# A change to a kernel

A Trainium2 kernel in Tile. Each change is traced through the code before it is run; then its result is given, and at the end why.

## The inputs

From the reference program:

~~~python
D_MODEL = 1024
BATCH = 1
SEQ = 256
DEPTH = 2
GRID_W = 64
CTX_LEN = 256
N_ATT_HEADS = 4
ATT_HEAD_DIM = 64
ATT_V_DIM = 2 * ATT_HEAD_DIM
QK_WIDTH = N_ATT_HEADS * 2 * ATT_HEAD_DIM
ATT_WIDTH = N_ATT_HEADS * ATT_V_DIM
CONV_WIDTH = D_MODEL // 4
CONV_WIDTH_K = 3
FOURIER_WIDTH = D_MODEL // 4
FOURIER_GROUPS = 4
FOURIER_GROUP_DIM = FOURIER_WIDTH // FOURIER_GROUPS
MIX_WIDTH = ATT_WIDTH + CONV_WIDTH + FOURIER_WIDTH
IN_WIDTH = 2 * QK_WIDTH + ATT_WIDTH + 3 * CONV_WIDTH + FOURIER_WIDTH
SPLITS = (QK_WIDTH, 2 * QK_WIDTH, 2 * QK_WIDTH + ATT_WIDTH,
          2 * QK_WIDTH + ATT_WIDTH + CONV_WIDTH,
          2 * QK_WIDTH + ATT_WIDTH + 2 * CONV_WIDTH,
          2 * QK_WIDTH + ATT_WIDTH + 3 * CONV_WIDTH)
D_FF = 4 * D_MODEL
Q_BLOCK = 128
ROPE_BASE = 10000.0
LN_EPS = 1e-5
RMS_EPS = 1e-5
DEEPNORM_ALPHA = (2 * DEPTH) ** 0.25
DEEPNORM_BETA = (8 * DEPTH) ** -0.25
EPS = 1e-6
MLA_HEADS = D_MODEL // 128
MLA_NOPE = 64
MLA_ROPE = 32
MLA_V = 64
def setup_inputs(seed=0):
    out = dict(first_inputs(seed))
    for name, value in second_inputs(seed + 1).items():
        if name != "x":
            out[name + "_2"] = value
    return out
def setup_inputs(seed=0):
    import zlib
    import numpy as np
    out = dict(_drawn_inputs(seed))
    spreads = {}
    factors = {'diff_lambda': 2.741,
     'subln_w': 8.0,
     'conv_b': 8.0,
     'ada_b_2': 2.877,
     'norm1_g_2': 4.324,
     'norm2_g_2': 3.803,
     'mla_q_norm_2': 8.0,
     'mla_w_uq_2': 2.79,
     'mla_kv_norm_2': 8.0,
     'mla_q_g_2': 8.0,
     'mla_k_g_2': 8.0,
     'cv_dw_b_2': 8.0,
     'cv_ln_g_2': 6.69,
     'cv_ln_b_2': 8.0,
     'rw_w2_2': 6.889,
     'rw_a2_2': 3.237,
     'rw_k_k_2': 5.409,
     'rw_k_a_2': 4.45,
     'rw_r_k_2': 3.6,
     'rw_gn_g_2': 8.0,
     'rw_gn_b_2': 8.0,
     'na_q_g_2': 8.0,
     'na_k_g_2': 8.0,
     'na_rpb_2': 8.0}
    for name, (base, spread) in spreads.items():
        noise = np.random.default_rng([zlib.crc32(name.encode()), seed]).standard_normal(out[name].shape)
        drawn = base * np.exp(spread * noise) if base else spread * noise
        out[name] = __import__('jax').numpy.asarray(drawn.astype(out[name].dtype))
    for name, factor in factors.items():
        out[name] = (out[name] * factor).astype(out[name].dtype)
    return out
~~~

## The kernel

This version passes the check below. Parts that the changes do not touch are left out, as marked.

~~~python
NF = 18
import math
from contextlib import ExitStack, contextmanager
import numpy as np
import concourse.bass as bass
import concourse.tile as tile
from concourse import mybir
F32 = mybir.dt.float32
F32R = mybir.dt.float32r
BF = mybir.dt.bfloat16
I32 = mybir.dt.int32
U32 = mybir.dt.uint32
AF = mybir.ActivationFunctionType
OP = mybir.AluOpType
AX = mybir.AxisListType
PSUM = bass.MemoryType.PSUM
D = 1024
# ... lines 18 to 20 left out
class Pack:
    def __init__(self):
        self.parts, self.at, self.n = [], {}, 0
    def add(self, name, a):
# ... lines 25 to 28 left out
        self.parts.append(full)
        self.n += a.shape[1]
    def array(self):
        return np.ascontiguousarray(np.concatenate(self.parts, 1))
class Packed:
    def __init__(self):
        self.parts, self.at, self.n = [], {}, 0
    def add(self, a, blocks, rows=None, where=()):
        rows = rows or a.shape[0]
        for r0 in range(0, a.shape[0], rows):
            for c0, w in blocks:
                z = a[r0:r0 + rows, c0:c0 + w].reshape(rows // 128, 128, w).transpose(1, 0, 2)
                self.at[(*where, r0, c0)] = (self.n, rows // 128, w)
                self.parts.append(z.reshape(-1))
                self.n += z.size
    def array(self):
        return np.ascontiguousarray(np.concatenate(self.parts))
# ... lines 46 to 58 left out
def lay_out(inp):
# ... lines 60 to 167 left out
    ss = -np.sin(2 * np.pi * (np.outer(tok, tok) % T) / T) / 16
    c1.add("dft_c", cs.reshape(2, 128, T).transpose(1, 0, 2).reshape(128, 512))
    c1.add("dft_s", ss.reshape(2, 128, T).transpose(1, 0, 2).reshape(128, 512))
# ... lines 171 to 196 left out
    for d, (st, inc) in enumerate((((s_ < t_), (s_ <= t_)), ((s_ > t_), (s_ >= t_)))):
        both = np.concatenate([-1.0 * st, inc], 1)
        both[64:] = np.concatenate([inc, -1.0 * st], 1)[64:]
        c3.add(f"gram{d}", np.concatenate([-1.0 * st, both], 1))
# ... lines 201 to 214 left out
class Kernel:
    def __init__(self, ctx, tc, a, cols, csts):
# ... lines 217 to 228 left out
        self.X = [None] * 4
        self.saved = self.dram.tile([2, 128, D], F32, name="saved")
# ... lines 231 to 233 left out
        self.small = ctx.enter_context(tc.tile_pool(name="small", bufs=4))
# ... lines 235 to 243 left out
    def dense(self, ring=3, slots=None, side=None):
        with ExitStack() as st:
            if slots is None:
                self.wp = st.enter_context(self.pool("wp"))
            else:
                ps = [st.enter_context(self.pool(f"ring{i}", side)) for i in range(len(slots))]
                self.slots = [ps[i] for i in slots]
            if slots is None:
                self.tmp = st.enter_context(self.pool("tmp"))
# ... lines 253 to 262 left out
    def pool(self, name, side=None):
        return self.tc.tile_pool(name=name, bufs=1, side=side, reuse_waits="tile")
    def open_x(self, tbs):
        self.xpool = ExitStack()
        p = self.xpool.enter_context(self.pool("xp", "right"))
        for tb in tbs:
            self.X[tb] = p.tile([128, D], F32, name=f"X{tb}")
# ... lines 270 to 301 left out
    def mod_split(self, h, l, src, scale, bias, which, he=None):
        nc = self.nc
        t = self.tmp.tile([128, 512], F32, name="tf", bufs=3)[:, :src.shape[1]]
# ... lines 305 to 327 left out
    def parts(self, src, le=None):
# ... lines 329 to 338 left out
    def by_features(self, src, ah, al, n, evac, halves=False, raw=None, le=None):
# ... lines 340 to 342 left out
        for part in (slice(n // 2, n), slice(0, n // 2)) if halves else (slice(0, n),):
            for f in range(0, w, 128):
                fw = min(128, w - f)
                if f not in ps:
                    ps[f] = self.psum(self.bank()), self.parts(raw[:, :, f:f + fw], le)
# ... lines 348 to 359 left out
    def by_pairs(self, src, ah, al, tbs, evac, ks=None):
        raw = self.load(src)
        kt, w = raw.shape[1], raw.shape[2]
        ws = [self.parts(raw[:, k0:min(k0 + 4, kt)]) for k0 in range(0, kt, 4)]
        for tp in tbs:
            ps = self.psum(self.bank())
            for i in range(2):
                ts = slice((tp * 2 + i) * 128, (tp * 2 + i + 1) * 128)
# ... lines 368 to 374 left out
            evac(tp, ps[:, :2 * w].rearrange("p (a b) -> p a b", a=2))
        self.fill(self.rate)
    def by_tokens(self, srcs, ah, al, tbs, evac, ks=None):
# ... lines 378 to 383 left out
        for n, (raw, k0, i) in enumerate(pairs):
            kn, w = min(2, raw.shape[1] - i), raw.shape[2]
            wh, wl = self.parts(raw[:, i:i + kn])
# ... lines 387 to 406 left out
    def rstd(self, var, eps, n=1, scale=1.0, out=None, eng=None):
        eng = eng or self.nc.vector
        s = self.small.tile([128, 32], F32, name="rstd", bufs=2)[:, :n] if out is None else out
        w = self.small.tile([128, 2, 32], F32, name="rsw", bufs=2)
        h, t = w[:, 0, :n], w[:, 1, :n]
        eng.tensor_scalar(h, var, -0.5 * scale, -0.5 * eps, OP.mult, OP.add)
        eng.tensor_scalar(s.bitcast(I32), h.bitcast(I32), -0.5, float(0x5f3759df - 2 ** 30 - 2 ** 22), OP.mult, OP.add)
        for _ in range(3):
            if n == 1:
                eng.tensor_scalar(t, s, s, h, OP.mult, OP.mult)
                eng.tensor_scalar(s, t, 1.5, s, OP.add, OP.mult)
            else:
                eng.tensor_tensor(t, s, s, OP.mult)
                eng.tensor_tensor(t, t, h, OP.mult)
                eng.scalar_tensor_tensor(s, t, 1.5, s, OP.add, OP.mult)
        return s
    def mods(self, w, l, b, cx, cc, name):
        m = dict(name=name, done=-1, limit=-1)
        m["row"] = [self.dram.tile([2, D], F32, name=f"modr{name}{i}") for i in range(2)]
        self.fillers.append((m, self.mods_steps(m, w[l], f"{b}{l}", cx, cc)))
        return m
    def mods_steps(self, m, w, b, cx, cc):
# ... lines 429 to 431 left out
        sl = self.small.tile([128, KT, 32], F32, name="sil", bufs=1)
# ... lines 433 to 437 left out
        for bank in range(3):
# ... lines 439 to 446 left out
            mr = self.small.tile([128, 512], F32, name="modrow", bufs=1)
            nc.scalar.copy(mr, ps)
            pt = self.psum()
            for s in range(4):
                self.transpose(pt[:, s * 128:(s + 1) * 128], mr[:, s * 128:(s + 1) * 128])
            v = pt.rearrange("p (s g r) -> p s g r", s=4, g=4)
            cs = slice(bank * 4, bank * 4 + 4)
            bias = self.cols[:, o + 16 * bank:o + 16 * bank + 16].rearrange("p (s g) -> p s g", s=4)
            c = m["col"][:, cs]
            nc.vector.tensor_tensor(c, v[:, :, :, 0:2], bias[:, :, :, None].to_broadcast([128, 4, 4, 2]), OP.add)
            nc.vector.tensor_scalar(m["col1"][:, cs], c, 1.0, None, OP.add)
            for sec, bk, g0 in ((0, 1, 0), (1, 2, 2)):
                if bk == bank:
                    gc = self.small.tile([128, 2, 2, 4], F32, name="gatec", bufs=1)
                    nc.vector.tensor_copy(gc, c[:, :, g0:g0 + 2].rearrange("p s g v -> p v g s"))
                    pt = self.psum()[:16, :128]
                    self.transpose(pt, gc.rearrange("p v g s -> p (v g s)"))
                    mr = self.small.tile([128, 512], F32, name="modrow", bufs=1)[:16, :128]
                    nc.scalar.copy(mr, pt)
                    nc.scalar.dma_start(m["row"][sec].rearrange("v (k f) -> (v k) f", f=128), mr)
            m["done"] = bank
            yield
    def mod_weights(self, src):
        if self.modpool:
            ws = [self.modpool() for _ in range(4)]
            for g, wt in enumerate(ws):
                self.nc.sync.dma_start(wt, src[:, g * 512:(g + 1) * 512])
            return ws
        wt = self.raw((1, 2048))[:, 0]
        self.last_load = self.nc.sync.dma_start(wt, src)
        return wt
    def fill(self, n=1):
        for _ in range(n):
            while self.fillers:
                m, steps = self.fillers[0]
                if m["name"] == "a0" and not self.between:
                    if self.nfill >= NF:
                        return
                    self.nfill += 1
                if m["done"] >= m["limit"] and m["done"] < 2:
                    return
                try:
                    next(steps)
                    break
                except StopIteration:
                    self.fillers.pop(0)
    def want(self, m, bank):
        m["limit"] = max(m["limit"], bank)
    def need(self, m, bank):
        self.want(m, bank)
        while m["done"] < bank:
            self.fill()
    def mcol(self, m, sec, kt, v, one=False):
        j = 2 * sec + kt // 4
        return m["col1" if one else "col"][:, (j // 4) * 4 + kt % 4, j % 4, v:v + 1]
    def row_in(self, src, out):
        return self.nc.scalar.dma_start(out, src[None, :].to_broadcast([out.shape[0], src.shape[0]]))
WBUFS = 4
HBUFS = 3
WIDE = ("pd", "pS", "pt", "pd", "pS")
BANKS = {"ps": 2, "pS": 2, "pt": 1, "pd": 2, "pm": 1}
AO = (0, 2, 3, 1)
WK = (6, 7, 4, 5, 0, 1, 2, 3)
WV = ((1, 0), (0,))
TB = {1: (0, 1), 2: (2, 3, 0, 1)}
FA, FW, FE = (0, 0), (1, 1), (0, 0)
BF = (4, 2, 4)
RM, LL = "pp", (0, 0, 0, 0)
NE = (0, 0, 1, 1)
class Block1(Kernel):
    def moments(self, tp):
        mv = self.small.tile([128, 2, 2], F32, name="bmv")
        for i in range(2):
            self.nc.vector.bn_aggr(mv[:, i], self.stats[2 * tp + i])
        if RM == "v2":
            r = self.rstd(mv[:, :, 1], 1e-5, 2)
            return mv, [r[:, i:i + 1] for i in range(2)]
        out = self.small.tile([128, 2], F32, name="bsd")
        es = dict(v=self.nc.vector, p=self.nc.gpsimd)
        return mv, [self.rstd(mv[:, i, 1:2], 1e-5, 1, out=out[:, i:i + 1], eng=es[RM[i]]) for i in range(2)]
    def normalize(self, tp):
        nc = self.nc
        mv, r = self.moments(tp)
        for i in range(2):
            x = self.X[2 * tp + i]
            if NE[2 * tp + i]:
                b = self.small.tile([128, 1], F32, name="bms")
                nc.gpsimd.tensor_scalar(b, mv[:, i, 0:1], -1.0, r[i], OP.mult, OP.mult)
                nc.scalar.activation(x, x, AF.Identity, scale=r[i], bias=b)
            else:
                nc.vector.tensor_scalar(x, x, mv[:, i, 0:1], r[i], OP.subtract, OP.mult)
    def last_norm(self, gb):
        nc = self.nc
        mv, r = self.moments(0)
        for i in range(2):
            nc.vector.scalar_tensor_tensor(self.X[i], self.X[i], mv[:, i, 0:1], gb[:, 0], OP.subtract, OP.mult)
        for i in range(2):
            nc.vector.scalar_tensor_tensor(self.X[i], self.X[i], r[i], gb[:, 1], OP.mult, OP.add)
    def gain_and_shift(self, tp, gb, eng):
        for i in range(2):
            x = self.X[2 * tp + i]
            eng.tensor_tensor(x, x, gb[:, 0], OP.mult)
            eng.tensor_tensor(x, x, gb[:, 1], OP.add)
    def by_kt(self, m, sec, v, one=False):
        j = 2 * sec
        b, g = j // 4, j % 4
        return m["col1" if one else "col"][:, b * 4:b * 4 + 4, g:g + 2, v].rearrange("p s g -> p g s")
    def affine(self, m, ng, sc, name):
        G = self.small.tile([128, 2, KT], F32, name=name, bufs=1)
        o, _ = self.col_at[ng]
        for v in range(2):
            self.nc.vector.tensor_tensor(G[:, v].rearrange("p (g s) -> p g s", g=2), self.by_kt(m, sc, v, True),
                                         self.cols[:, o:o + 8].rearrange("p (g s) -> p g s", g=2), OP.mult)
        return G
    def fold(self, m, sh, sc, ln):
        G, B = self.affine(m, f"{ln[0]}_g{ln[1]}", sc, "LG"), self.affine(m, f"{ln[0]}_b{ln[1]}", sc, "LB")
        for v in range(2):
            b = B[:, v].rearrange("p (g s) -> p g s", g=2)
            self.nc.vector.tensor_tensor(b, b, self.by_kt(m, sh, v), OP.add)
        return G, B
    def to_features(self, v, GB, h, l):
        G, B = GB
        vs = slice(v * 256, (v + 1) * 256)
        for k in range(0, KT, 2):
            ps = self.psum()
            for k2 in range(2):
                for i in range(2):
                    self.transpose(ps[:, k2 * 256 + i * 128:k2 * 256 + (i + 1) * 128],
                                   self.X[2 * v + i][:, (k + k2) * 128:(k + k2 + 1) * 128])
            for k2 in range(2):
                self.mod_split(h[:, k + k2, vs], l[:, k + k2, vs], ps[:, k2 * 256:(k2 + 1) * 256],
                               G[:, v, k + k2:k + k2 + 1], B[:, v, k + k2:k + k2 + 1], k2)
    def block1(self, mods):
        with self.pool("w4", "right") as self.fourth:
            self.need(mods[0], 0)
            for l in range(2):
                self.layer1(l, mods[l])
        self.fourth = None
    def layer1(self, l, m):
        nc, tc, a, tmp = self.nc, self.tc, self.a, self.tmp
        last = l == 1
        nt = 2 if last else 4
        tok, nv = nt * 128, nt // 2
        self.need(m, 0)
# ... lines 591 to 593 left out
        with ExitStack() as st:
            self.wide = "pd",
            self.mixer1(l, m, nt, st.enter_context(self.pool("att")))
        with ExitStack() as st:
# ... lines 598 to 600 left out
            self.mlp1(l, m, nt, st.enter_context(self.pool("mlp")))
    def mixer1(self, l, m, nt, at_pool):
        nc, tc, a, tmp, att = self.nc, self.tc, self.a, self.tmp, at_pool
# ... lines 604 to 611 left out
        ds_ = self.small.tile([128, 4], F32, name="dsum", bufs=1)
        nc.vector.tensor_reduce(ds_[:, 0:2], dp, AX.X, OP.add)
# ... lines 614 to 617 left out
        sub = self.small.tile([128, 1], F32, name="sub", bufs=1)
# ... lines 619 to 666 left out
        def attention(qb, kbs):
# ... lines 668 to 670 left out
            for h in range(4):
                rc = self.small.tile([128, 4], F32, name="rc")
                p = [att.tile([128, 512], F32, name="p", bufs=4) for _ in range(2)]
                for j in range(2):
# ... lines 675 to 677 left out
                    nc.vector.tensor_reduce(rc[:, j:j + 1], S[:, :nk * 128], AX.X, OP.max, negate=True)
                    nc.scalar.activation(p[j][:, :nk * 128], S[:, :nk * 128], AF.Exp, bias=rc[:, j:j + 1],
                                         accum_out=rc[:, 2 + j:3 + j])
# ... lines 681 to 693 left out
            ms = self.small.tile([128, 4], F32, name="ms")
            sq = tmp.tile([128, 512], F32, name="tf", bufs=3)
            nc.scalar.activation(sq, O, AF.Square)
            nc.vector.tensor_reduce(ms, sq.rearrange("p (h d) -> p h d", h=4), AX.X, OP.add)
            r = self.rstd(ms, 1e-5, 4, 1.0 / 128)
            o = tmp.tile([128, 512], F32, name="tf", bufs=3)
            nc.vector.tensor_tensor(o.rearrange("p (h d) -> p h d", h=4), O.rearrange("p (h d) -> p h d", h=4),
                                    r[:, :, None].to_broadcast([128, 4, 128]), OP.mult)
            pt = self.psum()
            for h in range(4):
                self.transpose(pt[:, h * 128:(h + 1) * 128], o[:, h * 128:(h + 1) * 128])
            nc.scalar.activation(mix[:, 0:4, qb * 128:(qb + 1) * 128], pt.rearrange("p (h d) -> p h d", h=4), AF.Copy,
                                 scale=sub)
        def conv(f, s, u, gb):
            ts = slice(s * T, (s + 1) * T)
            y = mix[:, 4 + f, ts]
            nc.vector.tensor_scalar(y, u[:, f, ts], self.col(f"convw{l}1", f), self.col(f"convb{l}", f), OP.mult, OP.add)
            for t, lo, hi in ((0, 1, T), (2, 0, T - 1)):
                nc.vector.scalar_tensor_tensor(y[:, lo:hi], u[:, f, s * T + lo + t - 1:s * T + hi + t - 1],
                                               self.col(f"convw{l}{t}", f), y[:, lo:hi], OP.mult, OP.add)
            nc.gpsimd.tensor_tensor(y, y, gb[:, f, ts], OP.mult)
        def fourier(f, s, fT):
            AB = att.tile([128, 2, 256], F32, name="ab", bufs=1)
            ps = self.psum()
            for i in range(2):
                self.mm(ps[:, i * 256:(i + 1) * 256], fT[:, f, s * T + i * 128:s * T + (i + 1) * 128],
                        self.c("dft_d"), True, True)
            nc.scalar.copy(AB, ps.rearrange("p (a b) -> p a b", a=2))
            ps = self.psum()
            n = 0
            for i in range(2):
                for w, nm in ((0, "dft_c"), (1, "dft_s")):
                    self.mm(ps[:, :T], AB[:, i, w * 128:(w + 1) * 128], self.c(nm)[:, i * T:(i + 1) * T], n == 0, n == 3)
                    n += 1
            nc.scalar.copy(mix[:, 6 + f, s * T:(s + 1) * T], ps[:, :T])
        def plain(c0):
            t = att.tile([128, 2, 512], F32, name="uf", bufs=2)
            self.by_features(W(c0), ahs, als, tok, lambda f, ps: nc.scalar.copy(t[:, f, :tok], ps[:, :tok]))
            return t
        def times_gc(f, ps):
            nc.vector.tensor_tensor(u[:, f, :tok], u[:, f, :tok], ps[:, :tok], OP.mult)
        order = AO if l == 0 else (0, 1)
        att_ = lambda n: attention(order[n], range(2, 4) if order[n] > 1 else range(4))
        att_(0)
        if l == 0:
            for i in range(2):
                for x, n in ((self.X[i], "x"), (self.X[2 + i], "ctx")):
                    tc.keep_in_program_order(nc.scalar.dma_start(x, a[n][i * 128:(i + 1) * 128]))
        fT = plain(2304)
        att_(1)
        for s in range(nv):
            for f in range(2):
                fourier(f, s, fT)
        if not last:
            att_(2)
        u = plain(1536)
        if not last:
            att_(3)
        self.by_features(W(2048), ahs, als, tok, times_gc)
        gb = plain(1792)
        for s in range(nv):
            for f in range(2):
                conv(f, s, u, gb)
        ah = tmp.tile([128, KT, 512], F32R, name="ah", bufs=1)
        al = tmp.tile([128, KT, 512], F32R, name="al", bufs=1)
        ahs, als = [ah[:, k] for k in range(KT)], [al[:, k] for k in range(KT)]
        for v in WV[last]:
            vs = slice(v * 256, (v + 1) * 256)
            for k in WK:
                self.split(ah[:, k, vs], al[:, k, vs], mix[:, k, vs], nc.gpsimd, nc.vector)
        self.fill(FA[last])
        self.rate = FW[last]
        self.need(m, 1)
# ... lines 767 to 773 stand in the diff
            self.residual(tb, j, t)
        self.wide = WIDE
        for j in range(2):
            cs = slice(j * 512, (j + 1) * 512)
            self.by_tokens(self.halves(a["w_out"], j * 512, l), ahs, als, TB[nv], evac, WK)
        self.fill(FE[last])
        self.rate = 1
    def residual(self, tb, j, t):
        nc = self.nc
        x = self.X[tb][:, j * 512:(j + 1) * 512]
        nc.vector.scalar_tensor_tensor(x, x, ALPHA, t, OP.mult, OP.add)
        nc.vector.bn_stats(self.stats[tb][:, j], x)
    def mlp1(self, l, m, nt, mlp):
        nc, tc, a, tmp = self.nc, self.tc, self.a, self.tmp
        tok, nv = nt * 128, nt // 2
        last = l == 1
        def rows(n):
            t = self.tmp.tile([128, 2, D], F32, name="gb", bufs=1)
            for i, k in enumerate(("_g", "_b")):
                tc.keep_in_program_order(self.row_in(a[n + k][l], t[:, i]))
            return t
        gb = rows("ln1")
        self.need(m, 2)
        GB = self.fold(m, 3, 4, ("ln1", l))
        ah = tmp.tile([128, KT, 512], F32R, name="ah", bufs=1)
        al = tmp.tile([128, KT, 512], F32R, name="al", bufs=1)
        ahs, als = [ah[:, k] for k in range(KT)], [al[:, k] for k in range(KT)]
        self.fill(BF[2 * l])
        for v in range(nv)[::-1]:
            self.normalize(v)
            self.to_features(v, GB, ah, al)
        for v in range(nv)[::-1]:
            self.gain_and_shift(v, gb, nc.gpsimd)
        self.ln2 = rows("ln2")
        G = mlp.tile([128, 2, D], F32, name="G")
        for v in range(nv):
            self.row_in(m["row"][1][v], G[:, v])
        acc = mlp.tile([128, 4, D], F32, name="acc", bufs=1)
        for c in range(4):
            hh, hl = [], []
            def act(f, ps):
                t = tmp.tile([128, 512], F32, name="tf", bufs=3)
                nc.scalar.activation(t[:, :tok], ps[:, :tok], AF.Relu)
                nc.vector.scalar_tensor_tensor(t[:, :tok], ps[:, :tok], 0.0, t[:, :tok], OP.max, OP.mult)
                h1 = mlp.tile([128, 512], F32R, name="hh", bufs=8)
                l1 = mlp.tile([128, 512], F32R, name="hl", bufs=8)
                self.split(h1[:, :tok], l1[:, :tok], t[:, :tok], nc.gpsimd, nc.vector)
                hh.append(h1)
                hl.append(l1)
            def add(tb, ps):
                ac = acc[:, tb, cs]
                if c == 0:
                    nc.scalar.copy(ac, ps)
                else:
                    nc.vector.tensor_tensor(ac, ps, ac, OP.add)
                if c == 3:
                    nc.vector.tensor_tensor(ac, ac, G[:, tb // 2, cs], OP.mult)
                    self.residual(tb, j, ac)
            for j in range(4):
                self.by_features(a["w_up"][l, 0, c * 1024 + j * 256], ahs, als, tok, act,
                                 c == j == 0 and nv == 2, None, nc.gpsimd if c == j == 0 and LL[2 * l] else None)
            if last and c == 3:
                self.even_begin()
            for j in range(2):
                cs = slice(j * 512, (j + 1) * 512)
                self.by_tokens(self.halves(a["w_down"], j * 512, l, first=c * 1024), hh, hl, TB[nv], add)
        for v in range(nv)[::-1] if not last else ():
# ... lines 841 to 850 left out
class Even(Block1):
    def rms_scaled(self, tb, out):
        nc = self.nc
        ss = self.small.tile([128, 1], F32, name="ss")
        nc.scalar.activation(out, self.X[tb], AF.Square, accum_out=ss)
        r = self.rstd(ss, 1e-6, 1, 1.0 / D, self.small.tile([128, 1], F32, name="xrs"))
        nc.vector.tensor_scalar(out, self.X[tb], r, None, OP.mult)
    def features(self, m, G, xn, ah, al, streams=(1, 0)):
        for s in streams:
            ss = slice(s * T, (s + 1) * T)
            for i in range(2):
                self.rms_scaled(2 * s + i, xn[s][:, i])
            for k in range(0, KT, 2):
# ... lines 864 to 868 left out
                for k2 in range(2):
                    self.mod_split(ah[:, k + k2, ss], al[:, k + k2, ss], ps[:, k2 * T:(k2 + 1) * T],
                                   G[:, s, k + k2:k + k2 + 1], self.mcol(m, 0, k + k2, s), k2)
    def head_norm(self, z, w, gain=None, eps=1e-6, r=None):
        nc = self.nc
        H = z.shape[1]
        ms = self.small.tile([128, 32], F32, name="hms", bufs=2)[:, :H]
        g = 512 // w // 4 * 4
        for h in range(0, H, g):
            sq = self.psum()[:, :g * w].rearrange("p (h d) -> p h d", h=g)
            nc.scalar.activation(sq, z[:, h:h + g], AF.Square)
            nc.vector.tensor_reduce(ms[:, h:h + g], sq, AX.X, OP.add)
        r_ = self.rstd(ms, eps, H, 1.0 / w, r)
# ... lines 882 to 894 left out
    def softmax_t(self, S, n, pool, scale=None, p=None):
        nc = self.nc
        rc = self.small.tile([128, 2], F32, name="rc")
        if p is None:
            p = pool.tile([128, 512], F32, name="p", tag=self.ptag[0], bufs=self.ptag[1])
        nc.vector.tensor_reduce(rc[:, 0:1], S[:, :n], AX.X, OP.max, negate=True)
        if scale is not None:
            nc.vector.tensor_tensor(rc[:, 0:1], rc[:, 0:1], scale, OP.mult)
        nc.scalar.activation(p[:, :n], S[:, :n], AF.Exp, bias=rc[:, 0:1], scale=1.0 if scale is None else scale,
                             accum_out=rc[:, 1:2])
# ... lines 905 to 910 left out
    def even_begin(self):
        nc, a, tmp, m = self.nc, self.a, self.tmp, self.m2[0]
# ... lines 913 to 918 left out
        xn = tmp.tile([128, 2, D], F32, name="xn1", bufs=1)
        self.features(m, self.eG, [None, xn], self.eh, self.el, [1])
    def even(self, m):
# ... lines 922 to 925 left out
        with ExitStack() as st:
            ev = self.ev = st.enter_context(self.pool("ev"))
            self.last_norm(self.ln2)
            self.features(m, self.eG, [self.tmp.tile([128, 2, D], F32, name="xn0", tag="gb", bufs=1)], self.eh, self.el, [0])
# ... lines 930 to 968 left out
            with self.later(CLATE, "ps"):
                at = ev.tile([16, T], F32, name="afft", tag="rope", bufs=1)
                self.rt[1] = self.choose(1, self.rx, at, (lambda n, dt: self.spare, "tf"), ("xh0", "xh1", "xl0", "xl1"))
            self.even_out(0, m)
            self.le = None
    def even_in(self, m):
        nc, a, ev, tmp = self.nc, self.a, self.ev, self.tmp
# ... lines 976 to 982 left out
        for c in range(2):
            sg = [tmp.tile([128, 512], F32, name="tf", bufs=3) for _ in range(2)]
# ... lines 985 to 1006 left out
        def latents(c0, k0, gain, g0, ms):
            def evac(f, ps):
                sq = tmp.tile([128, 512], F32, name="tf", bufs=3)
                nc.scalar.activation(sq, ps, AF.Square)
                t = tmp.tile([128, 512], F32, name="tf", bufs=3)
                nc.vector.tensor_scalar(t, ps, self.col(gain, g0 + f), None, OP.mult)
                self.split(lat_h[:, k0 + f], lat_l[:, k0 + f], t)
                for i in range(4):
                    self.mm(ms[:, 2 * i:2 * i + 2], sq[:, i * 128:(i + 1) * 128], one, g0 + f + i == 0, True)
            self.by_features(W(c0), ahs, als, 512, evac)
        def mean_root(ms, n):
            r = self.small.tile([128, 4], F32, name=f"lr{n}", bufs=1)
            return self.rstd(ms.rearrange("p (i t) -> p i t", t=2)[:, :, 0], 1e-6, 4, 1.0 / n, r)
        ms = self.psum()[:, :8]
        latents(384, 0, "kvnorm", 0, ms)
        rk = mean_root(ms, 256)
# ... lines 1023 to 1030 left out
        kt = tmp.tile([128, 512], F32, name="tf", bufs=3)[:64]
# ... lines 1032 to 1038 left out
        ms = self.psum()[:, :8]
        latents(0, 2, "qnorm", 0, ms)
        latents(256, 4, "qnorm", 2, ms)
        rq = mean_root(ms, 384)
# ... lines 1043 to 1054 left out
        flat = lambda z, tp: z[:, 2 * tp:2 * tp + 2].rearrange("p t h d -> p (t h) d")
        for tp in (1, 0):
            for i in range(2 * tp, 2 * tp + 2):
                nc.gpsimd.tensor_copy(K[:, i, :, 64:96], KR[:, i, None].to_broadcast([128, 8, 32]))
            self.head_norm(flat(K, tp), 96)
# ... lines 1060 to 1066 left out
        for tp in (1, 0):
            self.head_norm(flat(Q, tp), 96, r=self.er[:, 2 * tp:2 * tp + 2].rearrange("p t h -> p (t h)"))
# ... lines 1069 to 1073 left out
    def even_heads(self):
# ... lines 1075 to 1079 left out
        for h in range(8):
            qk = []
            for w in range(2):
# ... lines 1083 to 1086 left out
                for s in (1, 0):
                    ss = slice(s * T, (s + 1) * T)
                    if (s, w) in QC:
                        nc.vector.tensor_scalar(t[:, ss], ps[:96, ss], self.eg[:, s, w:w + 1], None, OP.mult)
                    else:
                        nc.scalar.activation(t[:, ss], ps[:96, ss], AF.Copy, scale=self.eg[:, s, w:w + 1])
# ... lines 1093 to 1125 left out
    def even_mix(self, s):
        nc, a, ev, tmp = self.nc, self.a, self.ev, self.tmp
# ... lines 1128 to 1134 left out
        for i in range(2):
            ps = self.psum(EP_)
            for f in range(4):
                self.transpose(ps[:, f * 128:(f + 1) * 128], CO[:, f, i * 128:(i + 1) * 128])
            st6 = self.small.tile([128, 6], F32, name="cst6")
            nc.vector.bn_stats(st6, ps)
            mv = self.small.tile([128, 2], F32, name="bmv")
            nc.vector.bn_aggr(mv, st6)
            r = self.rstd(mv[:, 1:2], 1e-6)
            nc.vector.tensor_scalar(cn[:, i], ps, mv[:, 0:1], r, OP.subtract, OP.mult)
        for f in range(0, 4, 2):
            ps = self.psum(EP_)
            for f2 in range(2):
                for i in range(2):
                    self.transpose(ps[:, f2 * T + i * 128:f2 * T + (i + 1) * 128], cn[:, i, (f + f2) * 128:(f + f2 + 1) * 128])
            for f2 in range(2):
                nc.scalar.activation(mix[:, 4 + f + f2], ps[:, f2 * T:(f2 + 1) * T], AF.Silu,
                                     scale=self.col("cvg", f + f2), bias=self.col("cvb", f + f2))
        (ph, th), (pl, tl) = ((ev, "lath"), (ev, "cv")) if s else ((tmp, "ah"), (tmp, "al"))
        h = ph.tile([128, KT, T], F32R, name=th, bufs=1)
        l = pl.tile([128, KT, T], F32R, name=tl, bufs=1)
        for k in (4, 6, 0, 2):
            self.split(h[:, k:k + 2], l[:, k:k + 2], mix[:, k:k + 2], nc.gpsimd, nc.vector)
        self.act[s] = h, l
    def add_gated(self, g, gv, v, j, ps):
        nc = self.nc
        cs = slice(j * 256, (j + 1) * 256)
        t = self.tmp.tile([128, 2, 256], F32, name="tf", bufs=3)
        nc.vector.tensor_tensor(t, ps, g[:, gv, None, cs].to_broadcast([128, 2, 256]), OP.mult)
        for i in range(2):
            x = self.X[v * 2 + i][:, cs]
            nc.vector.tensor_tensor(x, x, t[:, i], OP.add)
    def gated_add(self, m, which, W, ahs, als, v, g):
        nc = self.nc
        self.row_in(m["row"][which][v], g[:, 0])
        def evac(tb, ps):
            cs = slice(j * 512, (j + 1) * 512)
            t = self.tmp.tile([128, 512], F32, name="tf", bufs=3)
            nc.vector.tensor_tensor(t, ps, g[:, 0, cs], OP.mult)
            x = self.X[v * 2 + tb][:, cs]
            nc.vector.tensor_tensor(x, x, t, OP.add)
            self.route_block(2 * v + tb, j)
        for j in range(2):
            self.by_tokens(self.halves(W, j * 512), ahs, als, range(2), evac)
EXTRA = 13
CLATE = 1000
class Moe(Even):
    RING = ((0, 5, 6, 7, 4, 3, 11, 12, 13, 1, 2, 8, 9, 10), range(17))
    SIDE = ("right", None)
    def routing(self, i, m, nv):
        nc, a, pool = self.nc, self.a, self.tmp
        self.need(m, 2)
        q = self.rt = dict(n=0, parts=4, G=self.affine(m, f"n2g{i}", 4, "G2"))
        rt = pool.tile([128, 8, 16], F32, name="router", bufs=1)
        nc.scalar.dma_start(rt, a["router"][:, i * 128:(i + 1) * 128].rearrange("p (k e) -> p k e", k=8))
        q["GR"] = pool.tile([128, 2, 8, 16], F32, name="gr", bufs=1)
        sr = pool.tile([128, 8, 16], F32, name="sr", bufs=1)
        s = self.small.tile([128, 2, 16], F32, name="srs", bufs=1)
        on = pool.tile([128, 128], F32, name="on", bufs=1)
        nc.gpsimd.memset(on, 1.0)
        q["one"] = self.small.tile([16, 128], F32R, name="one", bufs=1)
        nc.gpsimd.tensor_copy(q["one"], on[:16])
        for v in range(nv):
            nc.gpsimd.tensor_tensor(q["GR"][:, v], rt, q["G"][:, v, :, None].to_broadcast([128, 8, 16]), OP.mult)
            sh = m["col"][:, 4:8, 2:4, v].rearrange("p s g -> p g s")[:, :, :, None].to_broadcast([128, 2, 4, 16])
            nc.vector.tensor_tensor(sr.rearrange("p (g s) e -> p g s e", g=2), rt.rearrange("p (g s) e -> p g s e", g=2),
                                    sh, OP.mult)
            nc.vector.tensor_reduce(s[:, v], sr.rearrange("p k e -> p e k"), AX.X, OP.add)
        q["c"] = self.small.tile([128, 2, 16], F32, name="lgc", bufs=1)
# ... lines 1204 to 1210 stand in the diff
        t = self.tmp.tile([128, 2, 2, 128], F32, name="tf", bufs=3)
        ps = self.psum()
        p4 = ps.rearrange("p (k i t) -> p k i t", k=2, i=2)
        for i in range(2):
            x = self.X[2 * tp + i]
            for k in range(2):
                self.transpose(p4[:, k, i], x[:, (2 * j + k) * 128:(2 * j + k + 1) * 128])
        nc.scalar.copy(t, p4)
        for i in range(2):
            tb = 2 * tp + i
            for k in range(2):
# ... lines 1222 to 1235 stand in the diff
        for k in range(4):
# ... lines 1237 to 1250 stand in the diff
        nc.vector.tensor_tensor(l3, l3, q["c"][:, v, None, :].to_broadcast([128, 2, 16]), OP.add)
        mx = self.small.tile([128, 2, 2], F32, name="lmx")
        af = p.tile([128, 2, 16], F32, name="aff")
        nc.vector.tensor_reduce(mx[:, :, 0], l3, AX.X, OP.max)
        nc.vector.tensor_tensor(af, l3, mx[:, :, 0:1].to_broadcast([128, 2, 16]), OP.subtract)
        ex = nc.scalar.activation(af, af, AF.Exp)
        nc.vector.tensor_reduce(mx[:, :, 1], af, AX.X, OP.add)
        nc.vector.reciprocal(mx[:, :, 1], mx[:, :, 1])
        nc.vector.tensor_tensor(af, af, mx[:, :, 1:2].to_broadcast([128, 2, 16]), OP.mult)
        pt = self.psum()
        for j in range(2):
            self.transpose(pt[:16, j * 128:(j + 1) * 128], af[:, j])
        nc.vector.tensor_copy(at, pt[:16, :T])
        iv = p.tile([16, 2, 32], F32, name="iv")
        ix = p.tile([16, 32], U32, name="ix")
        for r in range(4):
            s8 = slice(8 * r, 8 * r + 8)
            nc.vector.max(iv[:, 1, s8], at)
            nc.vector.max_index(ix[:, s8], iv[:, 1, s8], at)
            if r < 3:
                nc.vector.match_replace(at, iv[:, 1, s8], at, -1.0)
        nc.vector.tensor_copy(iv[:, 0], ix)
        xh, xl = ([p.tile([128, D], F32R, name="xn", tag=z, bufs=1) for z in tags[i:i + 2]] for i in (0, 2))
        with self.tc.issue_after(ex.ins):
            for i in range(2):
                for cs in (slice(0, 512), slice(512, 1024)):
                    t = scr[0]("xt", F32)
                    nc.scalar.activation(t, self.X[2 * v + i][:, cs], AF.Copy, scale=rs[:, i:i + 1])
                    self.split(xh[i][:, cs], xl[i][:, cs], t, None, nc.gpsimd)
        if scr[1] == "tf":
            dg = self.tmp.tile([128, 512], F32R, name="dg", tag="tf", bufs=3)
        else:
            dg = scr[0]("dg", F32R)
        dg = dg[:16].rearrange("p (e s) -> p e s", e=16)
        nc.vector.tensor_tensor(dg, iv[:, 0, None, :].to_broadcast([16, 16, 32]),
                                self.c("mask16", 16)[:, :16, None].to_broadcast([16, 16, 32]), OP.mult)
        ps = self.psum()
        self.mm(ps, q["one"], dg.rearrange("p e s -> p (e s)"), True, True)
        oh = p.tile([128, 2, 512], F32R, name="oh", bufs=ohs)
        for j in range(2):
            nc.vector.tensor_scalar(oh[:, j], ps, self.c("tokcol")[:, j:j + 1], None, OP.is_equal)
        return iv, oh, xh, xl
    def moe(self, i, m, nv):
        nc, tc, a = self.nc, self.tc, self.a
        nt = 2 * nv
        R = 16 * nv
        E = 4 // nv
        M = 32 * nv
        q = self.rt
        G = q["G"]
        with self.dense(slots=self.RING[i], side=self.SIDE[i]), ExitStack() as st:
            self.turn, self.loads = -1, 0
            mo = st.enter_context(self.pool("moe"))
            banks = {"ps": 2, "pu": 4, "pd": 2}
            if i:
                self.banks(banks)
            xs = [mo.tile([128, KT, 8, M], F32, name="xs0")]
            self.extra = {}
            if i:
                n = 64 * M // 2048
                w = mo.tile([128, n, 2048], F32, name="wx", tag="xs1")
                self.extra = {EXTRA + j: w[:, j] for j in range(n)}
            else:
                xs.append(mo.tile([128, KT, 8, M], F32, name="xs1"))
            def dispatch(c, v):
                _, oh, xh, xl = q[v]
# ... lines 1317 to 1352 left out
            def rest():
# ... lines 1354 to 1357 left out
                gate = p.tile([128, D], F32, name="g2", tag=tag, bufs=1)
# ... lines 1359 to 1373 left out
    def experts(self, i, g, E, M, nt, mo, xs, ivc, gate, rest):
# ... lines 1375 to 1398 left out
        hid = room([128, D], "hid")
# ... lines 1400 to 1409 left out
        ys = room([128, D], "ys")
# ... lines 1411 to 1417 left out
        for tb in range(nt):
# ... lines 1419 to 1434 left out
class Odd(Moe):
    def odd(self, m):
        nc, tc, a = self.nc, self.tc, self.a
        with ExitStack() as st:
            od = self.od = st.enter_context(self.pool("od"))
# ... lines 1440 to 1454 left out
            with self.dense(2), ExitStack() as s2:
# ... lines 1456 to 1462 left out
                g = out.tile([128, 1, D], F32, name="gate")
                ah = out.tile([128, 4, T], F32R, name="ah")
                al = out.tile([128, 4, T], F32R, name="al")
                with self.later(EP, "pg"):
                    ws = [self.parts(raw[0][:, :, :256], nc.gpsimd)]
# ... lines 1468 to 1474 left out
                for j in range(4):
                    w = ws[j] if j < 2 else self.parts(raw[1][:, :, (j - 2) * 256:(j - 1) * 256])
# ... lines 1477 to 1487 left out
    def odd_in(self, m, od):
        nc, a = self.nc, self.a
        W = lambda c0: a["od_w_in_2"][0, c0]
        with self.dense():
# ... lines 1492 to 1498 left out
            self.features(m, G, [od.tile([128, 2, D], F32, name=n, bufs=1) for n in ("nk", "nv")], ah, al)
# ... lines 1500 to 1538 left out
            self.tri = self.small.tile([128, 512], F32, name="modrow", bufs=1)
            nc.scalar.dma_start(self.tri, a["tri"])
            self.rates = [self.low_rank(0, tmp, "tf", 3, "ps")]
# ... lines 1542 to 1544 left out
            gain = self.small.tile([128, 1], F32, name="nag", bufs=1)
            nc.vector.tensor_scalar(gain, self.col("nag", 0), self.col("nag", 1), 0.125, OP.mult, OP.mult)
            for c0, n, dT in NO:
# ... lines 1548 to 1552 left out
                for j in range(2):
                    z = tmp.tile([128, 4, 256], F32, name="nz", bufs=2)[:, :n]
                    self.by_pairs(W(c0 + j * 256), ahs, als, range(n // 2),
                                   lambda tp, ps: nc.scalar.copy(z[:, tp * 2:tp * 2 + 2], ps))
# ... lines 1557 to 1562 left out
    def lengths(self):
# ... lines 1564 to 1567 left out
        ss = self.psum()
        for b in range(4):
            nc.vector.tensor_scalar(kk[:, b], self.k[:, b], self.col("k_k", b), None, OP.mult)
            sq = self.tmp.tile([128, 512], F32, name="tf", bufs=3)
            nc.scalar.activation(sq, kk[:, b], AF.Square)
            self.mm(ss[:8], hd[:, b], sq, b == 0, b == 3)
        rs = self.tmp.tile([128, 512], F32, name="tf", bufs=3)[:8]
        nc.vector.tensor_scalar(rs, ss[:8], 1e-12, None, OP.add)
        nc.vector.reciprocal(rs, rs)
        nc.scalar.activation(rs, rs, AF.Sqrt)
        for b in range(4):
            ps = self.psum()
            self.mm(ps, un[:, b * 128:(b + 1) * 128], rs, True, True)
# ... lines 1581 to 1589 left out
        for tb in range(4):
# ... lines 1591 to 1622 left out
    def rwkv(self, od, core, m):
# ... lines 1624 to 1626 left out
        ik = self.small.tile([128, 4], F32, name="ik", bufs=1)
        o, _ = self.col_at["k_a"]
        nc.vector.tensor_scalar(ik, self.cols[:, o:o + 4], -1.0, 1.0, OP.mult, OP.add)
        st = [{"LX": core.tile([128, 2, 32, 32], F32, name="fsx", bufs=1)}, {}]
        for d in range(2):
            st[d]["Lc"] = core.tile([128, 2, 4, 2, 64], F32, name=f"Lc{d}")
# ... lines 1633 to 1637 left out
        def begin(d):
            S = st[d]
# ... lines 1640 to 1649 left out
        def decays(d, b):
            S = st[d]
# ... lines 1652 to 1685 left out
        def gram(z, d, b, th):
            n, pg = 2 - th, pair()
            for i in range(2):
                for hf in range(2):
                    c = 4 * th + 2 * i + hf
                    w = slice(c * 128, c * 128 + 128) if n == 2 else slice(c * 64 + 256, c * 64 + 320)
                    for hh in range(2):
                        hr = slice(64 * hh, 64 * hh + 64)
                        self.mm(pg[64 * hf:64 * hf + 64, hh, i * n * 64:(i + 1) * n * 64], z[hr, c * 64:c * 64 + 64],
                                st[d]["AR"][hr, b, w], i == 0, i == 1)
# ... lines 1696 to 1698 left out
        def within(d, b):
            for th in range(2):
                p, mask = gram(st[d][b][0], d, b, th)
                L = st[d]["Lc"][:, :, b] if th else st[d]["gr"][:, :, b]
                nc.vector.tensor_tensor(L.rearrange("p t h c -> p h t c"), p, mask, OP.mult)
        def spill(d, b):
            S = st[d]
# ... lines 1706 to 1744 left out
        def gather(d):
            Lx, Lc = st[d]["gr"], st[d]["Lc"]
# ... lines 1747 to 1754 left out
            LM = od.tile([128, 2, 32, 32], F32, name="sgs", bufs=1) if d else st[0]["LX"]
            LM, X = LM[:, 0], LM[:, 1]
            nc.sync.dma_start(LM, scr[0].rearrange("q u s t -> (q u) s t"))
            st[d].update(scr=scr, LM=LM, X=X)
        def substitute(d):
            LM, X, scr = st[d]["LM"], st[d]["X"], st[d]["scr"]
# ... lines 1761 to 1774 left out
        def complete(d):
            Lx, Lc, scr = st[d]["gr"], st[d]["Lc"], st[d]["scr"]
# ... lines 1777 to 1852 left out
        bon = self.small.tile([128, 2, 8], F32, name="bon", bufs=1)
# ... lines 1854 to 1856 left out
        for tb in range(2):
            sq = core.tile([128, 8, 64], F32, name="sq", tag="t2", bufs=T2)
            nc.vector.tensor_tensor(sq, heads(V[:, tb]), bc(bon[:, tb]), OP.mult)
            nc.vector.tensor_tensor(heads(NKV[:, tb]), heads(NKV[:, tb]), sq, OP.add)
# ... lines 1861 to 1864 left out
        for d in range(2):
            st[d]["S"] = SS[:, d]
            nc.gpsimd.memset(st[d]["S"], 0.0)
        order = [[4, 5, 6, 7, 0, 1, 2, 3], [7, 6, 5, 4, 3, 2, 1, 0]]
        mv = {}
        for j in range(8):
            for d in range(2):
# ... lines 1872 to 1874 left out
                z = st[d]
                Sx = z["S"]
                tile_ = lambda n: core.tile([128, 512], F32, name=n, tag="t2", bufs=T2)
                if j % 2 == 0:
                    mv[d] = tile_("mv")
                    nc.sync.dma_start(mv[d], z["sp"][tb, :, 2])
# ... lines 1881 to 1889 left out
                Z, ps = mv[d], None
                if j:
# ... lines 1892 to 1899 left out
                    nc.vector.tensor_tensor(Z[hr], mv[d][hr], ps[hr], OP.subtract)
# ... lines 1901 to 1946 left out
        for tb in range(2):
            y = heads(NKV[:, tb])
            mu = self.small.tile([128, 2, 8], F32, name="gmu")
            nc.vector.tensor_reduce(mu[:, 0], y, AX.X, OP.add)
            nc.vector.tensor_scalar(mu[:, 0], mu[:, 0], 1.0 / 64, None, OP.mult)
            nc.vector.tensor_tensor(y, y, bc(mu[:, 0]), OP.subtract)
            sq = core.tile([128, 8, 64], F32, name="sq", tag="t2", bufs=T2)
            nc.scalar.activation(sq, y, AF.Square)
            nc.vector.tensor_reduce(mu[:, 1], sq, AX.X, OP.add)
            rr = self.rstd(mu[:, 1], 64e-5, 8, 1.0 / 64)
# ... lines 1957 to 1988 left out
def kernel(**inputs):
# ... lines 1990 to 1999 left out
    with tile.TileContext(nc, schedule_with_timeline_sim=True) as tc:
        with ExitStack() as st:
            Whole(st, tc, aps, cols, csts).whole(out[0])
    r = _run(nc, [ins], core_ids=[0])
    return r.results[0]["out_0"]
~~~

## The check

Each version is built for the chip and then run in the instruction-level simulator with its race detector on. The run must end, and the outputs must be finite and agree with the reference within bounds. A version can fail by a data race, a semaphore race, a deadlock, NaN or inf, wrong values, a read of memory that it has not written, or a refusal by the build. The simulator fills memory that was never written with NaN and refuses most reads of bytes that still belong to an earlier tile. Tile gives a tile its slot at its first write; tiles of one tag take their slots in the order in which the code first writes them, while other ready work may be reordered; a deadlock over slots is found when the kernel is built. The race detector takes semaphore waits and drains, with what follows from them, as order. Queue order serves between TensorE's matmuls and transposes, except in the row-tile case below; on another engine it does not order a compute instruction's write after an earlier compute instruction's read, whatever the distance. It also counts as data races, when nothing orders them, two engines on one PSUM bank and 32-partition quadrant, reads included; two matmuls from different row tiles of one tiling mode into one bank and quadrant; and two Pool instructions in which different Q7 cores both read or both write the same 16 partitions, the cores being counted from each operand's start partition. A wait on an engine's compute instruction covers its earlier compute instructions. Most reads of SBUF or PSUM bytes last written under another tensor's name are refused, padding included.

## Change 1, to the kernel above

~~~diff
--- before.py
+++ after.py
@@ -767,7 +767,7 @@
         G = att.tile([128, 2, D], F32, name="qk", bufs=1)
         for v in range(nv):
             self.row_in(m["row"][0][v], G[:, v])
-        self.stats = [self.small.tile([128, 2, 6], F32, name=f"bst{tb}", bufs=1) for tb in range(4)]
+        self.stats = [self.small.tile([128, 4, 6], F32, name=f"bst{tb}", bufs=1) for tb in range(4)]
         def evac(tb, ps):
             t = tmp.tile([128, 512], F32, name="tf", bufs=3)
             nc.vector.tensor_tensor(t, ps, G[:, tb // 2, cs], OP.mult)
@@ -1204,7 +1204,7 @@
         ps = self.psum()
         self.mm(ps[:, :nv * 16], on, s[:, :nv], True, True)
         nc.vector.tensor_copy(q["c"][:, :nv], ps[:, :nv * 16].rearrange("p (v e) -> p v e", e=16))
-        q["ss"] = self.small.tile([128, 4, 4], F32, name="xss", bufs=1)
+        q["st"] = [self.small.tile([128, 4, 6], F32, name=f"bst{tb}", bufs=1) for tb in range(4)]
         q["lg"] = self.psum(self.modtag)
     def route(self, tp, j):
         nc, q = self.nc, self.rt
@@ -1222,14 +1222,13 @@
                 self.mm(q["lg"][:, tb * 16:(tb + 1) * 16], t[:, k, i], q["GR"][:, tp, 2 * j + k],
                         q["n"] == 0, j == 3 and k == 1)
                 q["n"] += 1
-            sq = self.tmp.tile([128, 512], F32, name="tf", bufs=3)
-            nc.scalar.activation(sq[:, :256], self.X[tb][:, j * 256:(j + 1) * 256], AF.Square,
-                                 accum_out=q["ss"][:, tb, j:j + 1])
+            nc.vector.bn_stats(q["st"][tb][:, j], self.X[tb][:, j * 256:(j + 1) * 256])
     def route_block(self, tb, j):
         nc, q = self.nc, self.rt
         t = self.tmp.tile([128, 4, 128], F32, name="tf", bufs=3)
         ps = self.psum()
         x = self.X[tb][:, j * 512:(j + 1) * 512]
+        nc.vector.bn_stats(q["st"][tb][:, j], x)
         for k in range(4):
             self.transpose(ps[:, k * 128:(k + 1) * 128], x[:, k * 128:(k + 1) * 128])
         nc.scalar.copy(t, ps.rearrange("p (k t) -> p k t", k=4))
@@ -1237,14 +1236,16 @@
             self.mm(q["lg"][:, tb * 16:(tb + 1) * 16], t[:, k], q["GR"][:, tb // 2, 4 * j + k],
                     q["n"] == 0, j == 1 and k == 3)
             q["n"] += 1
-        sq = self.tmp.tile([128, 512], F32, name="tf", bufs=3)
-        nc.scalar.activation(sq, x, AF.Square, accum_out=q["ss"][:, tb, j:j + 1])
         q["parts"] = 2
     def choose(self, v, p, at, scr, tags, ohs=1):
         nc, q = self.nc, self.rt
         ms = self.small.tile([128, 2], F32, name="xms", bufs=1)
-        nc.vector.tensor_reduce(ms, q["ss"][:, 2 * v:2 * v + 2, :q["parts"]], AX.X, OP.add)
-        rs = self.rstd(ms, 1e-6, 2, 1.0 / D, self.small.tile([128, 2], F32, name=f"xrs{v}", bufs=1))
+        mv = self.small.tile([128, 2, 2], F32, name="xmv", bufs=1)
+        for i in range(2):
+            nc.vector.bn_aggr(mv[:, i], q["st"][2 * v + i][:, :q["parts"]])
+        nc.vector.tensor_tensor(ms, mv[:, :, 0], mv[:, :, 0], OP.mult)
+        nc.vector.tensor_tensor(ms, ms, mv[:, :, 1], OP.add)
+        rs = self.rstd(ms, 1e-6, 2, 1.0, self.small.tile([128, 2], F32, name=f"xrs{v}", bufs=1))
         l3 = p.tile([128, 2, 16], F32, name="lgs")
         nc.vector.tensor_tensor(l3, q["lg"][:, 32 * v:32 * v + 32].rearrange("p (t e) -> p t e", e=16),
                                 rs[:, :, None].to_broadcast([128, 2, 16]), OP.mult)
~~~

### Trace

1. The diff, hunk by hunk.
   - Hunk 1 (`mixer1`): `self.stats` goes from four `[128, 2, 6]` tiles to four `[128, 4, 6]` tiles, pool `small`, tags `bst0` to `bst3`, bufs=1.
   - Hunk 2 (`routing`): `q["ss"]` (`xss`, `[128, 4, 4]`) is removed. `q["st"]`, a list of four `[128, 4, 6]` tiles on the same tags `bst0` to `bst3`, is added.
   - Hunk 3 (`route`, `route_block`): the ScalarE Square with `accum_out` and its `tf` scratch are replaced in `route` by VectorE `bn_stats` of 256 columns into `q["st"][tb][:, j]`. `route_block` gains a `bn_stats` of 512 columns ahead of the transposes.
   - Hunk 4 (`route_block`, `choose`): the old Square with its scratch goes. `choose` gains `xmv` `[128, 2, 2]`, two `bn_aggr` over `[:, :q["parts"]]`, and mean squared plus variance; the `rstd` scale goes from 1/D to 1.0.

2. Space. Each `bst` tag grows from 48 to 96 bytes per partition, `xss` (64 bytes) goes and `xmv` (16 bytes) arrives. Growth is a few hundred bytes at most, padding included, so no sum is needed.

3. Arithmetic in `choose`. The old value is the sum of squares times 1/D plus eps. The new one is mean² + variance, which equals the mean of squares if the aggregated variance is the population one. The existing `moments` uses `mv[:, i, 1:2]` with plain eps as a layer-norm variance, which fits. Scale 1.0 in `rstd` gives `h = -0.5*var - 0.5*eps`, the same quantity. `ms` is written in full by the first `tensor_tensor` before the in-place add reads it. The values agree.

4. Groups read in `choose`: are they all written? `routing` sets `parts=4`, and `route` handles 256 columns for each j. The `j == 3` stop flag shows that j runs 0 to 3, so `[:, 0]` to `[:, 3]` are written and `[:, :4]` is read. `route_block` writes j = 0 and 1 and sets `q["parts"] = 2`, so `[:, :2]` is read. Each path aggregates groups of equal size, 4 of 256 or 2 of 512. Closed by the slice `:q["parts"]`.

5. Operands of the added instructions. `bn_stats` reads fp32 `X` in SBUF, up to 512 columns, and writes six fp32 values in SBUF; `residual` already runs the same instruction on 512-column slices of `X`. `route_block` reads `x` after `nc.vector.tensor_tensor(x, x, t, OP.add)` in `gated_add`. The Trainium skill's VectorE page says queue order alone does not make a read after a write safe on that engine, but Tile emits the semaphore from tile access history. The removed Squares took only their own waits and `tf` slots with them; later `tf` users carry their own dependencies.

6. Tag sharing between `self.stats` and `q["st"]`. With bufs=1, the first write into the new `bst0` must follow the last read of the old one. The last reader in block 1 is `self.last_norm(self.ln2)` at the start of `even`, through `moments(0)`. Tiles 2 and 3 of layer 1 are never written when `last` holds, as nt = 2. The `routing` call site is not printed, but `route_block` comes through `gated_add`, whose residual streams follow `last_norm`. No cycle appears from the printed lines.

7. The remaining readers of `self.stats`, now that it has four groups. The writer in block 1 is `residual`: `nc.vector.bn_stats(x...)` into `self.stats[tb][:, j]`, called with j from `for j in range(2)` in both `mixer1` and `mlp1`. By hand for layer 0, tb = 0:
   - j = 0 writes floats 0 to 5;
   - j = 1 writes floats 6 to 11;
   - no call has j = 2 or 3, so floats 12 to 23 of the 24 get no write.
   
   The reader is `moments`: `self.nc.vector.bn_aggr(mv[:, i], self.stats[2 * tp + i])`. It carries no slice, and no hunk touches it. Before the change it took 2 groups of 6, all written. Now it takes the whole `[128, 4, 6]` tile.

8. Does anything fill floats 12 to 23 first? The printed lines hold no memset on `bst`. In layer 0 of block 1 the tile is the first holder of its slot, since `small` is opened in the constructor and the tag has one slot. The bytes past 48 of each slot therefore have no writer under this name. `routing` uses the tags only later, and in layer 1 the tile is a new one with the same two missing groups.

9. The first trip of that reader. `mlp1` of layer 0 runs `for v in range(nv)[::-1]: self.normalize(v)`, so v = 1 comes first, with `self.moments(1)` and i = 0 reading `self.stats[2]`. `mixer1` wrote j = 0 and 1 there through `evac`. `bn_aggr` then consumes groups 2 and 3, which were never written and are filled with NaN by the simulator. If the run went on, the mean and variance for tb = 2 would be NaN, `rstd` would carry it, and `normalize` would spread it over all of `X[2]`. The other blocks repeat this: v = 0 reads `stats[0]` and `stats[1]`, and `last_norm` reads the layer 1 tiles.

10. Could `bn_aggr` ignore the extra groups by a count? Each group holds its own count and moments as data, and the operand is the full tile, so the unwritten groups enter the aggregate. An element count of zero in them would need a write, and step 8 finds none.

11. Weighing. The routing half of the change holds together: its reads are sliced to the written groups and its scale is consistent. The block 1 half widens the tile without narrowing the reader, so every schedule reaches a `bn_aggr` over 12 never-written floats per partition at the first `normalize`. The fault is a read of unwritten memory; NaN in the results is its consequence, and would be the report if the read itself were let through. Forecast: failure at the first `moments` by a read of never-written bytes, with NaN the next most likely label.

Verdict before the run: it reads memory that it has not written, or goes out of bounds (chance of passing: 3 in 100).

### Result

The version read memory that it had not written, or went out of bounds.

~~~text
RuntimeError: Attempt to read data for sbuf tensor bst2_1587 (id: 218) accessed memory that's partially uninitialized
~~~

## Trying a fix

Steps 7 to 9 found this fault: `bst2_1587` in the message is `self.stats[2]`, whose groups 2 and 3 stay unwritten when `moments(1)` aggregates it. The one unsliced reader, in `moments`, has to take only the two groups that `residual` writes.

~~~diff
--- before.py
+++ after.py
@@ -518,5 +518,5 @@
         mv = self.small.tile([128, 2, 2], F32, name="bmv")
         for i in range(2):
-            self.nc.vector.bn_aggr(mv[:, i], self.stats[2 * tp + i])
+            self.nc.vector.bn_aggr(mv[:, i], self.stats[2 * tp + i][:, :2])
         if RM == "v2":
             r = self.rstd(mv[:, :, 1], 1e-5, 2)
~~~

The slice `[:, :2]` covers floats 0 to 11, which `residual` writes with j = 0 and 1, and serves `normalize` and `last_norm` alike. It adds no tile and no space. What remains is whatever the first fault hid: the shared `bst` tags across routing, whose call sites are not printed, and expert choices that could shift with the differently rounded mean of squares. Both look unlikely to fail. Chance of passing: 88 in 100.

The patched version passed the check.

The pass confirms that slicing the reader in `moments` cures the fault. The patch adds no order and keeps both halves of the change; it gives up nothing. It does not prove the routing hunks one by one, since no run tested them alone, and the patched version was not run on a chip. The printed lines show no other reader to mend: the `bn_aggr` in `choose` is already sliced by `q["parts"]`.

## Why change 1 failed

The deciding rule is the check's: a version can fail by a read of memory that was never written, and `bn_aggr`'s read of such bytes is refused here. In the kernel before the change, the tile had exactly the two groups that `residual` fills, so the unsliced operand of `bn_aggr` was covered.

On a chip the extra groups would be whatever SBUF held and would enter mean and variance, by the code; not run.

The trace in hindsight. Steps 7 to 9 decided it, and they hold. The result settles step 10's doubt: the full operand is read and refused. Step 6 leaned on the unprinted call of `routing`; this failure came in the simulator, after the build, where a deadlock over slots is found, so it already supports the finding that the shared tags close no cycle, as does the pass of the patched version. The trace named no second fault, and the patched version showed none.

To carry over. When a change widens a tile whose tag a second user shares, check each existing reader that takes the tile without a slice against the groups its own writers fill.
